# A change to a kernel

A Trainium2 kernel in Tile for eight cores. Each change is traced through the code before it is run; then its result is given, and at the end why.

## The inputs

From the reference program:

~~~python
D_MODEL = 1024
BATCH = 1
SEQ = 512
DEPTH = 1
CHUNK = 64
D_MIX = D_MODEL
D_LRU = D_MIX // 2
D_SGU = D_MIX - D_LRU
LRU_HEADS = 8
LRU_HEAD_DIM = D_LRU // LRU_HEADS
CONV_WIDTH = 4
LRU_C = 8.0
SGU_HEADS = 8
SGU_HEAD_DIM = D_SGU // SGU_HEADS
SGU_BLOCK = 128
N_GROUPS = 4
EXPERTS_PER_GROUP = 8
N_EXPERTS = N_GROUPS * EXPERTS_PER_GROUP
TOP_K = 2
D_EXPERT = D_MODEL // 2
MOE_BLOCK = 512
EPS = 1e-6
kernel_name = "hybrid_rglru_gmlp_hmoe_block"
_drawn_inputs = setup_float32
def setup_float32(seed: int = 0) -> dict:
    key = jax.random.key(0)
    ks = jax.random.split(key, 32)
    f32 = jnp.float32
    L = DEPTH
    nrm = lambda k, shape, scale: jax.random.normal(k, shape, f32) * scale
    gain = lambda k, shape: 1.0 + 0.01 * jax.random.normal(k, shape, f32)
    base = jax.random.uniform(ks[10], (L, D_LRU), f32, 0.9, 0.999) ** (1.0 / LRU_C)
    lru_lambda = jnp.log(base) - jnp.log1p(-base)
    return {
        "x": nrm(ks[0], (BATCH, SEQ, D_MODEL), 1.0),
        "c": nrm(ks[1], (BATCH, D_MODEL), 1.0),
        "ada_w": nrm(ks[2], (L, D_MODEL, 6 * D_MODEL), D_MODEL ** -0.5),
        "ada_b": nrm(ks[3], (L, 6 * D_MODEL), 0.01),
        "norm1_g": gain(ks[4], (L, D_MODEL)),
        "w_in": nrm(ks[5], (L, D_MODEL, 2 * D_MIX), D_MODEL ** -0.5),
        "conv_w": nrm(ks[6], (L, CONV_WIDTH, D_LRU), CONV_WIDTH ** -0.5),
        "conv_b": nrm(ks[7], (L, D_LRU), 0.01),
        "gate_a_w": nrm(ks[8], (L, LRU_HEADS, LRU_HEAD_DIM, LRU_HEAD_DIM), LRU_HEAD_DIM ** -0.5),
        "gate_a_b": nrm(ks[9], (L, D_LRU), 0.01),
        "gate_i_w": nrm(ks[11], (L, LRU_HEADS, LRU_HEAD_DIM, LRU_HEAD_DIM), LRU_HEAD_DIM ** -0.5),
        "gate_i_b": nrm(ks[12], (L, D_LRU), 0.01),
        "lru_lambda": lru_lambda,
        "sgu_ln_g": gain(ks[13], (L, D_SGU)),
        "sgu_ln_b": nrm(ks[14], (L, D_SGU), 0.01),
        "sgu_w": nrm(ks[15], (L, SGU_HEADS, SGU_BLOCK, SGU_BLOCK), SGU_BLOCK ** -0.5),
        "sgu_b": gain(ks[16], (L, SGU_HEADS, SGU_BLOCK)),
        "w_out": nrm(ks[17], (L, D_MIX, D_MODEL), D_MIX ** -0.5),
        "norm2_g": gain(ks[18], (L, D_MODEL)),
        "router_group_w": nrm(ks[19], (L, D_MODEL, N_GROUPS), D_MODEL ** -0.5),
        "router_group_b": nrm(ks[20], (L, N_GROUPS), 0.01),
        "router_expert_w": nrm(ks[21], (L, D_MODEL, N_EXPERTS), D_MODEL ** -0.5),
        "router_expert_b": nrm(ks[22], (L, N_EXPERTS), 0.01),
        "expert_w1": nrm(ks[23], (L, N_EXPERTS, D_MODEL, D_EXPERT), D_MODEL ** -0.5),
        "expert_w3": nrm(ks[24], (L, N_EXPERTS, D_MODEL, D_EXPERT), D_MODEL ** -0.5),
        "expert_w2": nrm(ks[25], (L, N_EXPERTS, D_EXPERT, D_MODEL), D_EXPERT ** -0.5),
        "final_g": gain(ks[26], (D_MODEL,)),
    }
def setup_float32(seed=0):
    import zlib
    import numpy as np
    out = dict(_drawn_inputs(seed))
    spreads = {}
    factors = {'norm1_g': 12.86,
     'conv_b': 28.624,
     'gate_a_b': 64.0,
     'gate_i_b': 195.792,
     'sgu_ln_g': 200.0,
     'sgu_ln_b': 200.0,
     'sgu_b': 64.0,
     'norm2_g': 35.219,
     'router_group_b': 29.417,
     'router_expert_b': 118.173,
     'final_g': 164.374}
    for name, (base, spread) in spreads.items():
        noise = np.random.default_rng([zlib.crc32(name.encode()), seed]).standard_normal(out[name].shape)
        drawn = base * np.exp(spread * noise) if base else spread * noise
        out[name] = __import__('jax').numpy.asarray(drawn.astype(out[name].dtype))
    for name, factor in factors.items():
        out[name] = (out[name] * factor).astype(out[name].dtype)
    return out
def setup_inputs():
    return {k: jnp.asarray(v).astype(jnp.bfloat16) for k, v in setup_float32(0).items()}
~~~

## The kernel

This version passes the check below. Parts that the changes do not touch are left out, as marked.

~~~python
import math
import concourse.bass as bass
from concourse import mybir
BF = mybir.dt.bfloat16
F32 = mybir.dt.float32
ACT = mybir.ActivationFunctionType
OP = mybir.AluOpType
AX = mybir.AxisListType
ENG = mybir.EngineType
EPS = 1e-6
CAP = 72
OFF = 128 - CAP
OV = 2 * CAP - 128
def input_shard_spec():
    ax = ("core_a", "core_b", "hbm")
    return {
        "expert_w1": (None, ax, None, None),
        "expert_w3": (None, ax, None, None),
        "expert_w2": (None, ax, None, None),
        "ada_w": (None, ax, None),
        "c": (None, ax),
        "gate_a_w": (None, ax, None, None),
        "gate_i_w": (None, ax, None, None),
        "sgu_w": (None, ax, None, None),
        "sgu_b": (None, ax, None),
        "conv_w": (None, None, ax),
        "conv_b": (None, ax),
        "gate_a_b": (None, ax),
        "gate_i_b": (None, ax),
        "lru_lambda": (None, ax),
        "sgu_ln_g": (None, ax),
        "sgu_ln_b": (None, ax),
    }
def kernel(tc, ins, outs):
    nc = tc.nc
    ins = {k: v[tuple(slice(None) for _ in v.shape)] for k, v in ins.items()}
    V, S, G, T = nc.vector, nc.scalar, nc.gpsimd, nc.tensor
    with tc.sbuf_pool(name="sb", bufs=1) as pool, tc.psum_pool(name="ps", bufs=8) as pp:
        def sb(name, shape, dt=F32, tag=None):
            return pool.tile(shape, dt, name=name, tag=tag or name)
        def bank(name, dt=F32):
            return pp.tile([128, 512 if dt == F32 else 1024], dt, name=name, tag="bank")
        loads = []
        def after(i, j):
            tc.add_manual_dep(i.ins, j.ins.name, mybir.DependencyInfo(mybir.DependencyClass.Sync, mybir.DependencyReason.DATA))
        def ld(out, in_, depth=None, eng=None):
            i = (eng or nc.sync).dma_start(out=out, in_=in_)
            if depth:
                if len(loads) >= depth:
                    after(i, loads[-depth])
                loads.append(i)
            return i
# ... lines 53 to 55 left out
        Yall = sb("Yall", [128, 8, 128], BF)
        h2a = [sb("h2a%d" % h, [128, 4, 512], BF) for h in range(2)]
        Wd = sb("Wd", [128, 4, 4])
        Yr = [sb("Yr%d" % h, [128, 4, 512], BF) for h in range(2)]
        outA_ = sb("outA", [128, 8, 512], BF)
        outA = [outA_[0:64], outA_[64:128]]
        with tc.collective(replica_groups=[list(range(8))],
                           shared_outs=[modA[:], modB[:], statA[:], Yall[:], h2a[0][:], h2a[1][:], Wd[:],
                                        Yr[0][:], Yr[1][:], outA_[:]],
                           sems=12) as cc, \
                tc.manual_schedule(engines={ENG.SP, ENG.PE, ENG.Activation, ENG.DVE, ENG.Pool}):
            def send(i, dst, src, rep=None, rea=None, sizes=None):
                kw = dict(repeat=rep) if rep else dict(rearrange=rea)
                if sizes:
                    kw["sizes"] = sizes
                return cc.remote_dma_broadcast_einops(dst, src, remote_sem=cc.sems[i], **kw)
            def got(i, inc, dst):
                cc.wait_inc(cc.sems[i], inc, acquire=[dst])
            ccol = sb("ccol", [128, 1], BF)
            ld(ccol[:], ins["c"].rearrange("a p -> p a"))
            ada = sb("ada", [128, 6144], BF)
            ld(ada[:, 0:2048], ins["ada_w"][0][:, 0:2048])
            pidS = nc.sync.partition_id()
            xt = sb("xt", [128, 4, 1024], BF)
            xv = ins["x"][0].rearrange("(n p) d -> p n d", p=128)
            ld(xt[:, 0:2], xv[:, 0:2])
            vecs = sb("vecs", [65, 128], BF)
            chv = sb("chv", [8, 64], BF)
# ... lines 84 to 88 left out
            def small():
                def l(out, in_):
                    ld(out, in_, eng=nc.scalar)
                l(vecs[0:48], ins["ada_b"][0].rearrange("(m p) -> m p", p=128))
                l(vecs[48:56], ins["norm1_g"][0].rearrange("(m p) -> m p", p=128))
                l(vecs[56:64], ins["norm2_g"][0].rearrange("(m p) -> m p", p=128))
                l(vecs[64:65], ins["sgu_b"][0])
            def small2():
                def l(out, in_):
                    ld(out, in_, eng=nc.gpsimd)
                l(chv[0:4], ins["conv_w"][0])
                for i, n in enumerate(("conv_b", "gate_a_b", "gate_i_b", "lru_lambda")):
                    l(chv[4 + i:5 + i], ins[n])
                l(gw[:, 0], ins["gate_a_w"][0, 0])
                l(gw[:, 1], ins["gate_i_w"][0, 0])
                l(sguw[:], ins["sgu_w"][0, 0])
                l(lngb[:, 0], ins["sgu_ln_g"].broadcast_to([128, 64]))
                l(lngb[:, 1], ins["sgu_ln_b"].broadcast_to([128, 64]))
                l(wr[:, :, 0:4], ins["router_group_w"][0].rearrange("(k p) g -> p k g", p=128))
                l(wr[:, :, 4:36], ins["router_expert_w"][0].rearrange("(k p) g -> p k g", p=128))
                l(rb[:, 0:4], ins["router_group_b"].broadcast_to([64, 4]))
                l(rb[:, 4:36], ins["router_expert_b"].broadcast_to([64, 32]))
            win = sb("win", [128, 8, 4, 64], BF)
            wv = ins["w_in"][0].rearrange("(k p) (q c) -> p k q c", p=128, q=4)
            lw = [ld(win[:, k], wv[:, k, :, bass.ds(pidS * 64, 64)]) for k in range(8)]
            ld(xt[:, 2:4], xv[:, 2:4])
            D = 4
            for i in range(4):
                ld(ada[:, 2048 + 1024 * i:3072 + 1024 * i], ins["ada_w"][0][:, 2048 + 1024 * i:3072 + 1024 * i], D)
            wout = sb("wout", [128, 8, 1024], BF)
            for rr in range(4):
                for h in range(2):
                    wo = ins["w_out"][0, 512 * h:512 * h + 512].rearrange("(r c) d -> c r d", c=64)
                    ld(wout[64 * h:64 * h + 64, 2 * rr:2 * rr + 2], wo[:, 2 * rr:2 * rr + 2], D)
            w1, w3, w2 = {}, {}, {}
            def loadw(e, tag1, tag3, gate=None):
                for dst, name, tag in ((w1, "w1", tag1), (w3, "w3", tag3)):
                    t = sb("%s_%d" % (name, e), [128, 8, 512], BF, tag=tag)
                    src = ins["expert_" + name][0, e].rearrange("(k p) f -> p k f", p=128)
                    for i in range(4):
                        ld(t[:, 2 * i:2 * i + 2], src[:, 2 * i:2 * i + 2], D)
                    dst[e] = t
            for e in range(3):
                loadw(e, "w1_%d" % e, "w3_%d" % e)
            wz = sb("wz", [128, 512], BF)
            V.memset(wz[:], 0.0)
            pw = bank("warm")
            def warm(n):
                for i in range(n):
                    T.matmul(pw[:], wz[:, 0:128], wz[:], start=True, stop=True)
            warm(8)
            S.preload_act_table_set("natural_log_exp_and_others")
            th = sb("th", [128, 1])
            S.activation(th[:], ccol[:], ACT.Exp, scale=-1.0)
            small()
            idf = sb("idf", [128, 128])
            G.memset(idf[:], 0.0)
            G.affine_select(out=idf[:], in_=idf[:], compare_op=OP.not_equal, fill=1.0, base=0,
                            pattern=[[-1, 128]], channel_multiplier=1)
            mh = sb("mh", [128, 4])
            V.memset(mh[:], -0.5)
            cst = sb("cst", [128, 2])
            V.memset(cst[:, 0:1], EPS)
            V.memset(cst[:, 1:2], 0.25)
            onesb = sb("onesb", [128, 128], BF)
            V.memset(onesb[:], 1.0)
            selw = sb("selw", [128, 112], BF)
            V.memset(selw[:], 0.0)
            psuv = bank("psuv")
            V.memset(psuv[:], 0.0)
            trib = sb("trib", [128, 128], BF)
            G.affine_select(out=trib[:], in_=onesb[:], compare_op=OP.is_gt, fill=0.0, base=0,
                            pattern=[[1, 128]], channel_multiplier=-1)
            iof = sb("iof", [128, 4, CAP], tag="P")
            iot = sb("iot", [128, 4, CAP], BF)
            iov = sb("iov", [128, 4, OV])
            for e in range(2):
                G.iota(iof[:, e::2], pattern=[[0, 2], [1 - 2 * e, CAP]], base=-256 + e * (CAP - 1), channel_multiplier=0, allow_small_or_imprecise_dtypes=True)
                G.iota(iov[:, e::2], pattern=[[0, 2], [1 - 2 * e, OV]], base=CAP - 1 if e else OFF, channel_multiplier=0, allow_small_or_imprecise_dtypes=True)
            G.tensor_copy(iot[:], iof[:])
            idb = sb("idb", [128, 128], BF)
            V.tensor_copy(idb[:], idf[:])
            sel16 = sb("sel16", [128, 16])
            V.tensor_reduce(out=sel16[:], in_=idf[:].rearrange("p (a b) -> p b a", b=16), axis=AX.X, op=OP.add)
            V.tensor_copy(selw[:, 48:64], sel16[:])
            V.tensor_scalar(th[:], th[:], 1.0, None, OP.add)
            V.reciprocal(th[:], th[:])
            cond2 = sb("cond2", [128, 2], BF)
            V.tensor_mul(cond2[:, 0:1], th[:], ccol[:])
            V.scalar_tensor_tensor(cond2[:, 1:2], th[:], ccol[:], cond2[:, 0:1], OP.mult, OP.subtract)
            psmA = bank("psmA")
            for m in range(16):
                im = T.matmul(psmA[:, 2 * m:2 * m + 2], ada[:, 128 * m:128 * m + 128], cond2[:], start=True, stop=True)
                if m == 0:
                    after(lw[2], im)
            partA = sb("partA", [128, 16])
            V.tensor_reduce(out=partA[:], in_=psmA[:, 0:32].rearrange("p (m t) -> p m t", t=2), axis=AX.X, op=OP.add)
            incA = send(0, modA[:], partA[:], rep="R p f -> S p R f")
            small2()
            warm(3)
            xT = sb("xT", [128, 8, 512], BF)
            ssq = sb("ssq", [128, 4])
            rstd = sb("rstd", [128, 4])
            junk = sb("junk", [128, 1024], BF)
            wp2 = sb("wp2", [128, 1024], BF, tag="hs")
            def turnx(nn, k, eng):
                pst = bank("pst", BF)
                for kk in range(2):
                    for n in range(2):
                        T.transpose(pst[:, 256 * kk + 128 * n:256 * kk + 128 * n + 128],
                                    xt[:, 2 * nn + n, 128 * (k + kk):128 * (k + kk) + 128], idb[:])
                eng(xT[:, k:k + 2, 256 * nn:256 * nn + 256], pst[:, 0:512].rearrange("p (a b) -> p a b", a=2))
            def ssqx(nn, n, eng):
                a = ssq[:, 2 * nn + n:2 * nn + n + 1]
                if eng is V:
                    V.scalar_tensor_tensor(wp2[:], xt[:, 2 * nn + n], 1.0, xt[:, 2 * nn + n], OP.mult, OP.mult, accum_out=a)
                else:
                    S.activation(junk[:], xt[:, 2 * nn + n], ACT.Square, accum_out=a)
            def rstdx(nn):
                r = rstd[:, 2 * nn:2 * nn + 2]
                S.activation(r, ssq[:, 2 * nn:2 * nn + 2], ACT.Ln, scale=1.0 / 1024, bias=cst[:, 0:1])
                S.activation(r, r, ACT.Exp, scale=-0.5)
            for k in range(0, 8, 2):
                turnx(0, k, V.tensor_copy if k != 2 else S.copy)
            ssqx(0, 0, S)
            ssqx(0, 1, S)
            psv = bank("psv", BF)
            T.transpose(psv[:, 0:65], vecs[:], idb[0:65, 0:65])
            cv = sb("cv", [128, 65])
            V.tensor_copy(cv[:], psv[:, 0:65])
            warm(4)
            psv2 = bank("psv2", BF)
            ch = sb("ch", [64, 8])
            winf = win[:].rearrange("p k q c -> p k (q c)")
# ... lines 223 to 226 left out
            got(0, incA, modA[:])
            V.tensor_reduce(out=mA[:], in_=modA[:].rearrange("p r f -> p f r"), axis=AX.X, op=OP.add)
            V.tensor_add(mA[:], mA[:], cv[:, 0:16])
            V.scalar_tensor_tensor(sg1[:], mA[:, 8:16], 1.0, cv[:, 48:56], OP.add, OP.mult)
            def hi(k):
                if k < 3:
                    V.tensor_scalar(wp[:, 0, k], winf[:, k], sg1[:, k:k + 1], None, OP.mult)
                else:
                    S.activation(wp[:, 0, k], winf[:, k], ACT.Copy, scale=sg1[:, k:k + 1])
            def lo(k):
                V.scalar_tensor_tensor(wp[:, 1, k], winf[:, k], sg1[:, k:k + 1], wp[:, 0, k], OP.mult, OP.subtract)
            def uvmm(k, ns):
                for n in ns:
                    for hl in range(2):
                        T.matmul(psuv[:, 128 * n:128 * n + 128], xT[:, k, 128 * n:128 * n + 128], wp[:, hl, k, 128:256],
                                 start=False, stop=(k == 7 and hl == 1), skip_group_check=True)
            psz = [bank("psz%d" % hf) for hf in range(2)]
            def zmm(k, hf):
                for hl in range(2):
                    T.matmul(psz[hf][:, 0:256], wp[:, hl, k, 0:128], xT[:, k, 256 * hf:256 * hf + 256],
                             start=(k == 0 and hl == 0), stop=(k == 7 and hl == 1))
            psR = bank("psR")
            Rb = sb("Rb", [128, 512])
            def rmm(hf):
                for n in (2 * hf, 2 * hf + 1):
                    T.matmul(psR[:, 128 * n:128 * n + 128], rstd[:, n:n + 1].broadcast_to([128, 128]), idf[:], start=True, stop=True)
            hi(0)
            hi(1)
# ... lines 255 to 261 left out
            for k in range(8):
# ... lines 263 to 269 left out
                if k == 5:
                    T.transpose(psv2[0:64, 0:8], chv[:], idb[0:8, 0:8])
            S.copy(Rb[:, 0:256], psR[:, 0:256])
            V.tensor_copy(ch[:], psv2[0:64, 0:8])
            nsp = sb("nsp", [64, 1])
# ... lines 275 to 279 left out
            ssqx(1, 1, V)
            psb2 = bank("psb2")
            for o in (0, 2):
                for k in range(8):
                    T.matmul(psb2[:, 128 + o:130 + o], winf[:, k, 64 * o:64 * o + 128], sh1[:, k], start=(k == 0), stop=(k == 7))
            rstdx(1)
            bch = sb("bch", [128, 4])
            V.tensor_reduce(out=bch[:, 0:2], in_=psb2[:, 128:132].rearrange("p (a b) -> p a b", a=2), axis=AX.X, op=OP.add)
            swk = sb("swk", [64, 1])
            V.tensor_reduce(out=swk[:], in_=ch[:, 0:4], axis=AX.X, op=OP.add)
            V.tensor_scalar(bch[:, 2:3], bch[:, 0:1], -1.0, None, OP.mult)
            cbias = sb("cbias", [64, 1])
# ... lines 292 to 301 left out
            xc = sb("xc", [64, 512])
# ... lines 303 to 308 left out
            Y = sb("Y", [128, 8, 128], BF)
            Yv = Y[:].rearrange("p s (h t) -> p s h t", h=2)
            H = [slice(0, 256), slice(256, 512)]
            def conv(hf):
                c, o = H[hf], 256 * hf
                V.tensor_mul(q[:, 3 + o:259 + o], psz[hf][:, 0:256], Rb[:, c])
                if hf == 0:
                    turnx(1, 0, S.copy)
                    turnx(1, 2, S.copy)
                S.activation(xc[:, c], q[0:64, 3 + o:259 + o], ACT.Identity, scale=ch[:, 3:4], bias=cbias[:])
                for k in range(3):
                    V.scalar_tensor_tensor(xc[:, c], q[0:64, o + k:o + k + 256], ch[:, k:k + 1], xc[:, c], OP.mult, OP.add)
            def geluz(hf):
                c, o = H[hf], 256 * hf
                S.activation(gg[:, c], q[64:128, 3 + o:259 + o], ACT.Gelu_apprx_tanh, bias=bch[64:128, 0:1])
            psgt = [None, None]
            def gatemm(hf):
                c = H[hf]
                psgt[hf] = bank("psgate")
                T.matmul(psgt[hf][0:64, 0:256], gw[:, 0], xcb[:, c], start=True, stop=True)
                T.matmul(psgt[hf][0:64, 256:512], gw[:, 1], xcb[:, c], start=True, stop=True)
            def gatetanh(hf):
                c = H[hf]
                S.activation(tr[:, c], psgt[hf][0:64, 0:256], ACT.Tanh, scale=0.5, bias=hb[:, 0:1])
                S.activation(ti[:, c], psgt[hf][0:64, 256:512], ACT.Tanh, scale=0.5, bias=hb[:, 1:2])
# ... lines 334 to 354 left out
            U, W = slice(0, 64), slice(64, 128)
# ... lines 356 to 453 left out
            mB = sb("mB", [128, 32])
# ... lines 455 to 463 left out
            for k in range(8):
                for hl in range(2):
                    T.matmul(psrb[0:64, 0:36], mBh[:, 8 + k, hl:hl + 1].broadcast_to([128, 64]), wr[:, k],
                             start=(k == 0 and hl == 0), stop=(k == 7 and hl == 1))
            rbias = sb("rbias", [64, 36])
            V.tensor_add(rbias[:], psrb[0:64, 0:36], rb[:])
# ... lines 470 to 475 left out
            h2 = [sb("h2_%d" % h, [64, 512], BF) for h in range(2)]
            psx = [bank("psx%d" % pc) for pc in range(4)]
            pslg = bank("pslg")
            psh = bank("psh", BF)
            for pc in range(4):
                for m in (2 * pc, 2 * pc + 1):
                    for r in range(8):
                        for hl in range(2):
                            T.matmul(psx[pc][:, 64 * (m % 2):64 * (m % 2) + 64], wout[:, r, 128 * m:128 * m + 128],
                                     Yall[:, r, 64 * hl:64 * hl + 64], start=(r == 0 and hl == 0), stop=(r == 7 and hl == 1))
            for pc in range(5):
                ms = slice(2 * pc, 2 * pc + 2)
                if pc < 4:
                    for m in (2 * pc, 2 * pc + 1):
                        V.scalar_tensor_tensor(x2T[:, m], psx[pc][:, 64 * (m % 2):64 * (m % 2) + 64], mB[:, m:m + 1], xTo[:, m], OP.mult, OP.add)
                    for m in (2 * pc, 2 * pc + 1):
                        S.activation(tb[:, 0, m], x2T[:, m], ACT.Copy, scale=sg2[:, m:m + 1])
                    S.activation(sq[:, ms], x2T[:, ms], ACT.Square)
                if pc:
                    for m in (2 * pc - 2, 2 * pc - 1):
                        V.scalar_tensor_tensor(tb[:, 1, m], x2T[:, m], sg2[:, m:m + 1], tb[:, 0, m], OP.mult, OP.subtract)
                if pc < 4:
                    G.tensor_copy(x2b[:, 0, ms], x2T[:, ms])
                    G.tensor_sub(x2b[:, 1, ms], x2T[:, ms], x2b[:, 0, ms])
            for pc in range(4):
                for m in range(2 * pc, 2 * pc + 2):
                    T.matmul(pslg[0:64, 64:65], sq[:, m], onesb[:, 0:1], start=(m == 0), stop=(m == 7), skip_group_check=True)
                for m in range(2 * pc, 2 * pc + 2):
                    T.transpose(psh[0:64, 128 * m:128 * m + 128], tb[:, 0, m], idb[:])
                for k in range(2 * pc, 2 * pc + 2):
                    for hl in range(2):
                        T.matmul(pslg[0:64, 0:36], tb[:, hl, k], wr[:, k], start=False, stop=(k == 7 and hl == 1), skip_group_check=True)
            rs2 = sb("rs2", [64, 1])
            S.activation(rs2[:], pslg[0:64, 64:65], ACT.Ln, scale=1.0 / 1024, bias=cst[0:64, 0:1])
            S.activation(rs2[:], rs2[:], ACT.Exp, scale=-0.5)
            lg = sb("lg", [64, 36])
            V.scalar_tensor_tensor(lg[:], pslg[0:64, 0:36], rs2[:], rbias[:], OP.mult, OP.add)
            iH = S.activation(h2[0][:], psh[0:64, 0:512], ACT.Copy, scale=rs2[:])
            incH = [None, None]
            incH[0] = send(4, h2a[0][:], h2[0][:], rep="R (j p) f -> S (R p) j f", sizes=dict(p=16))
            loadw(3, "xT", "xt")
            w2[2] = sb("w2_2", [128, 4, 1024], BF)
            w2[3] = sb("w2_3", [128, 4, 1024], BF)
            w2[0] = sb("w2_0", [128, 4, 1024], BF, tag="ada")
            w2[1] = sb("w2_1", [128, 4, 1024], BF, tag="wout")
            fg = sb("fg", [64, 1024], BF)
            ld(fg[:], ins["final_g"].unsqueeze(0).broadcast_to([64, 1024]))
            for h in range(2):
                for e in (2, 3, 0, 1):
                    src = ins["expert_w2"][0, e].rearrange("(k p) f -> p k f", p=128)
                    for i in range(2):
                        ld(w2[e][:, 2 * i:2 * i + 2, 512 * h:512 * h + 512], src[:, 2 * i:2 * i + 2, 512 * h:512 * h + 512], D)
            psf = [bank("psf%d" % h) for h in range(3)]
            gm = sb("gm", [64, 1])
            V.tensor_reduce(out=gm[:], in_=lg[:, 0:4], axis=AX.X, op=OP.max)
            gsel = sb("gsel", [64, 4])
            V.tensor_scalar(gsel[:], lg[:, 0:4], gm[:], 1.0, OP.is_ge, OP.subtract)
            ml = sb("ml", [64, 4, 8])
            V.scalar_tensor_tensor(ml[:], gsel[:].unsqueeze(2).broadcast_to([64, 4, 8]), 1e30,
                                   lg[:, 4:36].rearrange("p (g e) -> p g e", g=4), OP.mult, OP.add)
            mlf = ml[:].rearrange("p g e -> p (g e)")
            ngm = sb("ngm", [64, 1])
            V.tensor_scalar(ngm[:], gm[:], -1.0, None, OP.mult)
            t8 = sb("t8", [64, 8])
            V.max(t8[:], mlf)
            eg = sb("eg", [64, 4])
            den = sb("den", [64, 1])
            S.activation(eg[:], lg[:, 0:4], ACT.Exp, bias=ngm[:], accum_out=den[:])
            nt1 = sb("nt1", [64, 1])
            V.tensor_scalar(nt1[:], t8[:, 0:1], -1.0, None, OP.mult)
            ex = sb("ex", [64, 32])
            S.activation(ex[:], mlf, ACT.Exp, bias=nt1[:])
            e2 = sb("e2", [64, 1])
            V.scalar_tensor_tensor(ex[:], mlf, t8[:, 1:2], ex[:], OP.is_ge, OP.mult, accum_out=e2[:])
            V.tensor_mul(den[:], e2[:], den[:])
            V.reciprocal(den[:], den[:])
            Ws = sb("Ws", [64, 8, 4])
            iW = V.tensor_scalar(Ws[:], ex[:].rearrange("p (s e) -> p s e", s=8), den[:], None, OP.mult)
            incW = send(6, Wd[:], Ws[:], rea="R (j p) S f -> S (R p) j f", sizes=dict(p=16))
            S.activation(h2[1][:], psh[0:64, 512:1024], ACT.Copy, scale=rs2[:])
            incH[1] = send(5, h2a[1][:], h2[1][:], rep="R (j p) f -> S (R p) j f", sizes=dict(p=16))
            S.preload_act_table_set("silu_and_others")
            after(loads[41], iH)
            after(loads[42], iW)
            for m in range(8):
                for hl in range(2):
                    for rows, p in ((slice(0, 64), 0),) if m < 4 else ((slice(0, 32), 1), (slice(32, 64), 2)):
                        T.matmul(psf[p][rows, 128 * (m % 4):128 * (m % 4) + 128], x2b[:, hl, m, rows], idb[:], start=(m % 4 == 0 and hl == 0), stop=False, skip_group_check=True)
            warm(14)
            got(6, incW, Wd[:])
            Mb = sb("Mb", [128, 4, 4], BF)
            V.tensor_scalar(Mb[:], Wd[:], 0.0, None, OP.is_gt)
            psp = bank("psp")
            Mf = Mb[:].rearrange("p j e -> p (j e)")
            T.matmul(psp[:, 0:16], trib[:], Mf, start=True, stop=False, skip_group_check=True)
            for j in range(3):
                T.matmul(psp[:, 4 * j + 4:16].rearrange("p (a b) -> p a b", b=4), onesb[:],
                         Mb[:, j:j + 1].broadcast_to([128, 3 - j, 4]), start=False, stop=(j == 2), skip_group_check=True)
            for j in range(4):
                T.matmul(psp[:, 16:20], onesb[:], Mb[:, j], start=False, stop=(j == 3), skip_group_check=True)
            pos = sb("pos", [128, 4, 4], BF)
            posf = pos[:].rearrange("p j e -> p (j e)")
            V.scalar_tensor_tensor(posf, Mf, -256.0, psp[:, 0:16], OP.mult, OP.add)
            P = sb("P", [128, 4, 4, CAP], BF)
            for j in range(4):
                V.tensor_tensor(P[:, j], iot[:], pos[:, j].unsqueeze(2).broadcast_to([128, 4, CAP]), OP.is_equal)
            msk = sb("msk", [128, 4, OV], BF)
            V.tensor_tensor(msk[:], iov[:], psp[:, 16:20].unsqueeze(2).broadcast_to([128, 4, OV]), OP.is_lt)
            Pw = sb("Pw", [128, 4, 2, 128], BF, tag="win")
            Po = sb("Po", [128, 4, 2, OV], BF)
            for j in range(4):
                Pv = P[:, j].rearrange("p (a b) c -> p a b c", b=2)
                Wv = Wd[:, j].rearrange("p (a b) -> p a b", b=2)
                G.tensor_mul(Pw[:, j, :, 0:CAP], Pv[:, :, 0], Wv[:, :, 0:1].broadcast_to([128, 2, CAP]))
                G.tensor_mul(Pw[:, j, :, CAP:128], Pv[:, :, 1, OV:CAP], Wv[:, :, 1:2].broadcast_to([128, 2, CAP - OV]))
                G.tensor_mul(Po[:, j], Pv[:, :, 1, 0:OV], Wv[:, :, 1:2].broadcast_to([128, 2, OV]))
                G.tensor_add(Pw[:, j, :, OFF:CAP], Pw[:, j, :, OFF:CAP], Po[:, j])
            def win_(e):
                o = 128 * (e // 2) + OFF * (e % 2)
                return slice(o, o + CAP)
            XT = sb("XT", [128, 8, 256], BF, tag="wp")
            def gath(k, j, psg):
                for e in range(4):
                    T.matmul(psg[:, win_(e)], h2a[k // 4][:, j, 128 * (k % 4):128 * (k % 4) + 128], P[:, j, e],
                             start=(j == 0 and e == 0), stop=(j == 3), skip_group_check=True)
            def gout(k, psg):
                if k % 2:
                    V.tensor_scalar(XT[:, k], psg[:, 0:256], mB[:, 8 + k:9 + k], None, OP.add)
                else:
                    S.activation(XT[:, k], psg[:, 0:256], ACT.Identity, bias=mB[:, 8 + k:9 + k])
            got(4, incH[0], h2a[0][:])
            pg = [bank("psg") for k in range(4)]
            for j in range(4):
                for k in range(4):
                    gath(k, j, pg[k])
            for k in range(4):
                gout(k, pg[k])
            got(5, incH[1], h2a[1][:])
            for k in range(4, 8):
                psg = bank("psg")
                for j in range(4):
                    gath(k, j, psg)
                gout(k, psg)
            at = [sb("at%d" % e, [128, 4, CAP], BF) for e in range(4)]
            for e in range(4):
                ps1 = bank("ps1")
                ps3 = bank("ps3")
                for w, ps in ((w1, ps1), (w3, ps3)):
                    for fc in range(4):
                        for k in range(8):
                            T.matmul(ps[:, CAP * fc:CAP * fc + CAP], w[e][:, k, 128 * fc:128 * fc + 128], XT[:, k, win_(e)],
                                     start=(k == 0), stop=(k == 7))
                if e == 0:
                    PT = sb("PT", [128, 2, 512], BF, tag="gg")
                    for s in range(2):
                        psT = bank("psT", BF)
                        for j in range(4):
                            T.transpose(psT[:, 128 * j:128 * j + 128], Pw[:, j, s], idb[:])
                        S.copy(PT[:, s], psT[:, 0:512])
                sl = sb("sl%d" % (e % 2), [128, 4, CAP], tag="xc" if e % 2 else "q")
                S.activation(sl[:].rearrange("p a b -> p (a b)"), ps1[:, 0:4 * CAP], ACT.Silu)
                ov = slice(OFF, CAP) if e % 2 == 0 else slice(0, OV)
                V.tensor_mul(sl[:, :, ov], sl[:, :, ov], msk[:, e].unsqueeze(1).broadcast_to([128, 4, OV]))
                V.tensor_mul(at[e][:].rearrange("p a b -> p (a b)"), sl[:].rearrange("p a b -> p (a b)"), ps3[:, 0:4 * CAP])
            S.preload_act_table_set("natural_log_exp_and_others")
            yT = sb("yT", [128, 8, 256], BF, tag="w1_0")
            ye = sb("ye", [128, 2, 1024], BF, tag="w3_0")
            Yp = [sb("Yp%d" % h, [128, 4, 512], BF, tag="w%d_1" % (1 + 2 * h)) for h in range(2)]
            def down(ms):
                for m in ms:
                    ps2 = bank("ps2")
                    for e in range(4):
                        for fc in range(4):
                            T.matmul(ps2[:, win_(e)], w2[e][:, fc, 128 * m:128 * m + 128], at[e][:, fc],
                                     start=(e == 0 and fc == 0), stop=(fc == 3), skip_group_check=True)
                    if m % 2:
                        V.tensor_scalar(yT[:, m], ps2[:, 0:256], mB[:, 24 + m:25 + m], None, OP.mult)
                    else:
                        S.activation(yT[:, m], ps2[:, 0:256], ACT.Copy, scale=mB[:, 24 + m:25 + m])
            def turn(h):
                for s in range(2):
                    pst2 = bank("pst2", BF)
                    for m in range(4):
                        T.transpose(pst2[:, 128 * m:128 * m + 128], yT[:, 4 * h + m, 128 * s:128 * s + 128], idb[:])
                    (V.tensor_copy if s % 2 else S.copy)(ye[:, s, 512 * h:512 * h + 512], pst2[:, 0:512])
            incR = [None, None, None]
            def comb(h, js):
                for j in js:
                    psc = bank("psc")
                    for s in range(2):
                        T.matmul(psc[:], PT[:, s, 128 * j:128 * j + 128], ye[:, s, 512 * h:512 * h + 512], start=(s == 0), stop=(s == 1))
                    if j == 3 and h == 1:
                        V.tensor_copy(Yp[h][:, j, 0:256], psc[:, 0:256])
                        S.copy(Yp[h][:, j, 256:512], psc[:, 256:512])
                    else:
                        (V.tensor_copy if j % 2 else S.copy)(Yp[h][:, j], psc[:])
                    if h == 1 and j % 2:
                        i = j // 2
                        incR[1 + i] = send(8 + 3 * i, Yr[1][:, 2 * i:2 * i + 2], Yp[1][:, 2 * i:2 * i + 2], rea="R (S p) j f -> S (R p) j f", sizes=dict(p=16))
                if h == 0 and j == 3:
                    incR[0] = send(7, Yr[0][:], Yp[0][:], rea="R (S p) j f -> S (R p) j f", sizes=dict(p=16))
            down(range(6))
            turn(0)
            down(range(6, 8))
            comb(0, (0, 1))
            turn(1)
            comb(0, (2, 3))
            comb(1, range(4))
            fs = sb("fs", [64, 4])
            xo = sb("xo", [64, 512], tag="mul")
            ob = sb("ob", [128, 512], BF)
            got(7, incR[0], Yr[0][:])
            for j in range(4):
                T.matmul(psf[0][0:64], selw[:, 48 - 16 * j:112 - 16 * j], Yr[0][:, j], start=False, stop=(j == 3), skip_group_check=True)
            S.activation(junk[0:64, 0:512], psf[0][0:64], ACT.Square, accum_out=fs[:, 0:1])
            V.tensor_mul(xo[:], psf[0][0:64], fg[:, 0:512])
            V.tensor_scalar(fs[:, 1:2], fs[:, 0:1], 1.0 / 1024, EPS, OP.mult, OP.add)
            incO = []
            R2 = [slice(0, 32), slice(32, 64)]
            for i in range(2):
                got(8 + 3 * i, incR[1 + i], Yr[1][:, 2 * i:2 * i + 2])
                for j in range(2):
                    T.matmul(psf[1 + i][R2[i]], selw[:, 48 - 16 * j:80 - 16 * j], Yr[1][:, 2 * i + j], start=False, stop=(j == 1), skip_group_check=True)
            for i in range(2):
                rows = R2[i]
                S.activation(junk[rows, 0:512], psf[1 + i][rows], ACT.Square, accum_out=fs[rows, 2:3])
                S.activation(fs[rows, 2:3], fs[rows, 2:3], ACT.Ln, scale=1.0 / 1024, bias=fs[rows, 1:2])
                S.activation(fs[rows, 2:3], fs[rows, 2:3], ACT.Exp, scale=-0.5)
                if i:
                    S.activation(ob[64:96], xo[rows], ACT.Copy, scale=fs[rows, 2:3])
                V.scalar_tensor_tensor(ob[64 * i + 32:64 * i + 64], psf[1 + i][rows], fs[rows, 2:3], fg[rows, 512:1024], OP.mult, OP.mult)
                if not i:
# ... lines 708 to 710 left out
            for i in range(2):
                got(9 + i, incO[i], outA[i])
                for h in range(2):
                    nc.sync.dma_start(out=ov[i, h], in_=outA_[64 * i + 32 * h:64 * i + 32 * h + 32])
~~~

## The check

Each version is built for the chip and then run in the instruction-level simulator with its race detector on. The run must end, and the outputs must be finite and agree with the reference within bounds. A version can fail by a data race, a semaphore race, a deadlock, NaN or inf, wrong values, a read of memory that it has not written, or a refusal by the build. The simulator fills memory that was never written with NaN and refuses most reads of bytes that still belong to an earlier tile. Tile gives a tile its slot at its first write; tiles of one tag take their slots in the order in which the code first writes them, while other ready work may be reordered; a deadlock over slots is found when the kernel is built.

## Change 1, to the kernel above

~~~diff
--- before.py
+++ after.py
@@ -11,6 +11,7 @@
 CAP = 72
 OFF = 128 - CAP
 OV = 2 * CAP - 128
+LIM = CAP
 def input_shard_spec():
     ax = ("core_a", "core_b", "hbm")
     return {
@@ -166,6 +167,10 @@
                 G.iota(iof[:, e::2], pattern=[[0, 2], [1 - 2 * e, CAP]], base=-256 + e * (CAP - 1), channel_multiplier=0, allow_small_or_imprecise_dtypes=True)
                 G.iota(iov[:, e::2], pattern=[[0, 2], [1 - 2 * e, OV]], base=CAP - 1 if e else OFF, channel_multiplier=0, allow_small_or_imprecise_dtypes=True)
             G.tensor_copy(iot[:], iof[:])
+            io8 = sb("io8", [1, 8])
+            G.iota(io8[:], pattern=[[64, 8]], base=0, channel_multiplier=0, allow_small_or_imprecise_dtypes=True)
+            one8 = sb("one8", [1, 8])
+            V.memset(one8[:], 1.0)
             idb = sb("idb", [128, 128], BF)
             V.tensor_copy(idb[:], idf[:])
             sel16 = sb("sel16", [128, 16])
@@ -581,11 +586,28 @@
                 V.tensor_tensor(P[:, j], iot[:], pos[:, j].unsqueeze(2).broadcast_to([128, 4, CAP]), OP.is_equal)
             msk = sb("msk", [128, 4, OV], BF)
             V.tensor_tensor(msk[:], iov[:], psp[:, 16:20].unsqueeze(2).broadcast_to([128, 4, OV]), OP.is_lt)
+            cnt = sb("cnt", [128, 20])
+            V.tensor_copy(cnt[:], psp[:, 0:20])
+            lim = sb("lim", [128, 4])
+            for e in range(2):
+                V.tensor_scalar(lim[:, e::2], cnt[:, 17 - e:20:2], float(CAP), -1.0, OP.min, OP.mult)
+            V.tensor_scalar(lim[:], lim[:], 128.0, float(LIM), OP.add, OP.min)
+            kept = sb("kept", [128, 4, 4])
+            V.tensor_tensor(kept[:], cnt[:, 0:16].rearrange("p (j e) -> p j e", j=4), lim[:].unsqueeze(1).broadcast_to([128, 4, 4]), OP.is_lt)
+            Wm = sb("Wm", [128, 4, 4])
+            V.tensor_mul(Wm[:], Wd[:], kept[:])
+            over = sb("over", [128, 4])
+            V.tensor_sub(over[:], cnt[:, 16:20], lim[:])
+            nrf = sb("nrf", [1, 2])
+            V.tensor_reduce(out=nrf[:, 0:1], in_=over[0:1], axis=AX.X, op=OP.max)
+            V.scalar_tensor_tensor(io8[:], io8[:], nrf[:, 0:1], one8[:], OP.is_lt, OP.mult, accum_out=nrf[:, 1:2])
+            nri = sb("nri", [1, 1], mybir.dt.int32)
+            V.tensor_copy(nri[:], nrf[:, 1:2])
             Pw = sb("Pw", [128, 4, 2, 128], BF, tag="win")
             Po = sb("Po", [128, 4, 2, OV], BF)
             for j in range(4):
                 Pv = P[:, j].rearrange("p (a b) c -> p a b c", b=2)
-                Wv = Wd[:, j].rearrange("p (a b) -> p a b", b=2)
+                Wv = Wm[:, j].rearrange("p (a b) -> p a b", b=2)
                 G.tensor_mul(Pw[:, j, :, 0:CAP], Pv[:, :, 0], Wv[:, :, 0:1].broadcast_to([128, 2, CAP]))
                 G.tensor_mul(Pw[:, j, :, CAP:128], Pv[:, :, 1, OV:CAP], Wv[:, :, 1:2].broadcast_to([128, 2, CAP - OV]))
                 G.tensor_mul(Po[:, j], Pv[:, :, 1, 0:OV], Wv[:, :, 1:2].broadcast_to([128, 2, OV]))
@@ -637,9 +659,77 @@
                 ov = slice(OFF, CAP) if e % 2 == 0 else slice(0, OV)
                 V.tensor_mul(sl[:, :, ov], sl[:, :, ov], msk[:, e].unsqueeze(1).broadcast_to([128, 4, OV]))
                 V.tensor_mul(at[e][:].rearrange("p a b -> p (a b)"), sl[:].rearrange("p a b -> p (a b)"), ps3[:, 0:4 * CAP])
+            Yov = sb("Yov", [128, 4, 1024], BF, tag="w3_0")
+            for j in range(4):
+                G.memset(Yov[:, j], 0.0)
+            nr = nc.values_load(nri[0:1, 0:1], engines=(ENG.DVE, ENG.PE, ENG.Activation, ENG.Pool, ENG.SP), min_val=0, max_val=8)
+            with tc.If(nr > 0):
+                posx = sb("posx", [128, 4, 4])
+                io64 = sb("io64", [128, 64], tag="iov")
+                G.iota(io64[:], pattern=[[1, 64]], base=0, channel_multiplier=0, allow_small_or_imprecise_dtypes=True)
+                V.tensor_scalar(posx[:], Wd[:], 0.0, 1e6, OP.is_gt, OP.mult)
+                V.tensor_add(posx[:], posx[:], cnt[:, 0:16].rearrange("p (j e) -> p j e", j=4))
+                V.tensor_sub(posx[:], posx[:], lim[:].unsqueeze(1).broadcast_to([128, 4, 4]))
+                V.tensor_scalar(posx[:], posx[:], 1e6, None, OP.subtract)
+                fA = sb("fA", [128, 4096], BF, tag="xt")
+                fB = sb("fB", [128, 4096], BF, tag="w1_0")
+                PTf = sb("PTf", [128, 2, 512], BF, tag="w1_1")
+                wf = [sb("wf%d" % i, [128, 4096], BF, tag=t) for i, t in enumerate(("w1_2", "w3_2", "xT"))]
+                XTf = fA[:, 0:2048].rearrange("p (k c) -> p k c", k=8)
+                yTf = fA[:, 2048:4096].rearrange("p (k c) -> p k c", k=8)
+                yef = fB[:, 0:2048].rearrange("p (s d) -> p s d", s=2)
+                Pf = fB[:, 2048:3072].rearrange("p (j c) -> p j c", j=4)
+                Pwf = fB[:, 3072:4096].rearrange("p (j c) -> p j c", j=4)
+                pf, pf1, pf3 = (bank("fb%d" % i) for i in range(3))
+                pt = bank("fbt", BF)
+                slf = sb("slf", [128, 256], tag="q")
+                atf = sb("atf", [128, 256], BF, tag="xc")
+                with tc.For_i(0, nr, 1):
+                    for j in range(4):
+                        V.tensor_tensor(Pf[:, j].rearrange("p (e c) -> p e c", e=4), io64[:].unsqueeze(1).broadcast_to([128, 4, 64]),
+                                        posx[:, j].unsqueeze(2).broadcast_to([128, 4, 64]), OP.is_equal)
+                        V.tensor_tensor(Pwf[:, j].rearrange("p (e c) -> p e c", e=4), Pf[:, j].rearrange("p (e c) -> p e c", e=4),
+                                        Wd[:, j].unsqueeze(2).broadcast_to([128, 4, 64]), OP.mult)
+                    V.tensor_scalar(posx[:], posx[:], 64.0, None, OP.subtract)
+                    for k in range(8):
+                        for j in range(4):
+                            T.matmul(pf[:, 0:256], h2a[k // 4][:, j, 128 * (k % 4):128 * (k % 4) + 128], Pf[:, j], start=(j == 0), stop=(j == 3))
+                        V.tensor_scalar(XTf[:, k], pf[:, 0:256], mB[:, 8 + k:9 + k], None, OP.add)
+                    for e in range(4):
+                        nc.sync.dma_start(out=wf[0][:].rearrange("p (k f) -> p k f", k=8), in_=ins["expert_w1"][0, e].rearrange("(k p) f -> p k f", p=128))
+                        nc.sync.dma_start(out=wf[1][:].rearrange("p (k f) -> p k f", k=8), in_=ins["expert_w3"][0, e].rearrange("(k p) f -> p k f", p=128))
+                        nc.sync.dma_start(out=wf[2][:].rearrange("p (k f) -> p k f", k=4), in_=ins["expert_w2"][0, e].rearrange("(k p) f -> p k f", p=128))
+                        for w, ps in ((wf[0], pf1), (wf[1], pf3)):
+                            for fc in range(4):
+                                for k in range(8):
+                                    T.matmul(ps[:, 64 * fc:64 * fc + 64], w[:, 512 * k + 128 * fc:512 * k + 128 * fc + 128], XTf[:, k, 64 * e:64 * e + 64],
+                                             start=(k == 0), stop=(k == 7))
+                        S.activation(slf[:], pf1[:, 0:256], ACT.Silu)
+                        V.tensor_mul(atf[:], slf[:], pf3[:, 0:256])
+                        for m in range(8):
+                            pf2 = pf
+                            for fc in range(4):
+                                T.matmul(pf2[:, 0:64], wf[2][:, 1024 * fc + 128 * m:1024 * fc + 128 * m + 128], atf[:, 64 * fc:64 * fc + 64],
+                                         start=(fc == 0), stop=(fc == 3))
+                            V.tensor_scalar(yTf[:, m, 64 * e:64 * e + 64], pf2[:, 0:64], mB[:, 24 + m:25 + m], None, OP.mult)
+                    for s in range(2):
+                        for h in range(2):
+                            for m in range(4):
+                                T.transpose(pt[:, 128 * m:128 * m + 128], yTf[:, 4 * h + m, 128 * s:128 * s + 128], idb[:])
+                            V.tensor_copy(yef[:, s, 512 * h:512 * h + 512], pt[:, 0:512])
+                        for j in range(4):
+                            T.transpose(pt[:, 128 * j:128 * j + 128], Pwf[:, j, 128 * s:128 * s + 128], idb[:])
+                        V.tensor_copy(PTf[:, s], pt[:, 0:512])
+                    for j in range(4):
+                        for h in range(2):
+                            pc = pf
+                            for s in range(2):
+                                T.matmul(pc[:], PTf[:, s, 128 * j:128 * j + 128], yef[:, s, 512 * h:512 * h + 512], start=(s == 0), stop=(s == 1))
+                            V.tensor_add(Yov[:, j, 512 * h:512 * h + 512], Yov[:, j, 512 * h:512 * h + 512], pc[:])
             S.preload_act_table_set("natural_log_exp_and_others")
-            yT = sb("yT", [128, 8, 256], BF, tag="w1_0")
-            ye = sb("ye", [128, 2, 1024], BF, tag="w3_0")
+            yy = sb("yy", [128, 4096], BF, tag="w1_0")
+            yT = yy[:, 0:2048].rearrange("p (k c) -> p k c", k=8)
+            ye = yy[:, 2048:4096].rearrange("p (s d) -> p s d", s=2)
             Yp = [sb("Yp%d" % h, [128, 4, 512], BF, tag="w%d_1" % (1 + 2 * h)) for h in range(2)]
             def down(ms):
                 for m in ms:
@@ -657,18 +747,14 @@
                     pst2 = bank("pst2", BF)
                     for m in range(4):
                         T.transpose(pst2[:, 128 * m:128 * m + 128], yT[:, 4 * h + m, 128 * s:128 * s + 128], idb[:])
-                    (V.tensor_copy if s % 2 else S.copy)(ye[:, s, 512 * h:512 * h + 512], pst2[:, 0:512])
+                    (V.tensor_copy if s % 2 and not h else S.copy)(ye[:, s, 512 * h:512 * h + 512], pst2[:, 0:512])
             incR = [None, None, None]
             def comb(h, js):
                 for j in js:
                     psc = bank("psc")
                     for s in range(2):
                         T.matmul(psc[:], PT[:, s, 128 * j:128 * j + 128], ye[:, s, 512 * h:512 * h + 512], start=(s == 0), stop=(s == 1))
-                    if j == 3 and h == 1:
-                        V.tensor_copy(Yp[h][:, j, 0:256], psc[:, 0:256])
-                        S.copy(Yp[h][:, j, 256:512], psc[:, 256:512])
-                    else:
-                        (V.tensor_copy if j % 2 else S.copy)(Yp[h][:, j], psc[:])
+                    V.tensor_add(Yp[h][:, j], psc[:], Yov[:, j, 512 * h:512 * h + 512])
                     if h == 1 and j % 2:
                         i = j // 2
                         incR[1 + i] = send(8 + 3 * i, Yr[1][:, 2 * i:2 * i + 2], Yp[1][:, 2 * i:2 * i + 2], rea="R (S p) j f -> S (R p) j f", sizes=dict(p=16))
~~~

### Trace

1. The hunks in order.
   - `LIM = CAP` = 72.
   - Constants `io8` and `one8`, both [1,8] F32.
   - After `msk`: `cnt`, `lim`, `kept`, `Wm`, `over`, `nrf`, `nri`. `Pw` and `Po` take weights from `Wm` where they took `Wd`.
   - After the expert loop: `Yov` (tag w3_0), `values_load`, and a `tc.If` holding a `tc.For_i`. The If uses tags iov, xt, w1_0, w1_1, w1_2, w3_2, xT, q and xc, plus four banks.
   - `yT` and `ye` become views of one tile `yy` (tag w1_0).
   - `turn(1)` copies on Scalar only.
   - `comb` replaces its copies by `V.tensor_add(Yp, psc, Yov)`.

2. Constants. `G.iota(io8[:], pattern=[[64, 8]])` writes 0, 64, ..., 448 on partition 0, and `V.memset(one8[:], 1.0)` fills the other. Both are SBUF and both are fully written. The first reader is the `scalar_tensor_tensor` much later, which Tile orders behind the Pool write. This closes.

3. Which columns feed `lim`? `psp[:, 0:16]` holds the exclusive ranks and `psp[:, 16:20]` the totals, and `cnt` copies all 20 columns.
   - For e = 0, `cnt[:, 17:20:2]` is columns 17 and 19, the totals of experts 1 and 3, written to `lim[:, 0::2]`.
   - For e = 1, `cnt[:, 16:20:2]` is columns 16 and 18, written to `lim[:, 1::2]`.
   - Each is min(partner, 72) times -1, then +128, then capped at 72. With partner 50, lim = min(78, 72) = 72. With partner 72 or more, lim = 56.
   - Shapes are [128,2] on both sides. The index pairing is right.

4. Does `kept` remove a weight that the passing version needed? The pair shares 128 columns: `win_(0)` = 0..71, `win_(1)` = 56..127, with the odd expert's slots reversed. A token of rank r in expert 0 sits in column r, and in expert 1 in column 127 - r.
   - With totals a, b and a + b <= 128, both at most 72, lim of a is at least a, so every selected rank passes and `Wm` equals `Wd`.
   - With totals 72 and 60, lim is 68 and 56. Expert 1's live slots 56..59 land in columns 71..68, and expert 0 keeps 0..67. No kept column carries two tokens.
   - Unselected tokens have `Wd` 0, so their `kept` value is irrelevant.
   - The ordinary path keeps its values where nothing overflows. Where something does, dropped tokens have rank >= lim.

5. Trip count. `over` = total - lim, and its maximum on partition 0 goes to `nrf[:, 0:1]`. All partitions hold equal totals, because `onesb` is the stationary operand.
   - `io8 < over` times 1, summed by `accum_out`, gives the number of r with 64r < over.
   - Over = 0 or negative gives 0; over = 1 gives 1; over = 64 gives 1; over = 65 gives 2; the largest, 512 - 56 = 456, gives 8, which matches `max_val=8`.
   - The scalar `nrf[:, 0:1]` and the accumulator `nrf[:, 1:2]` are different columns. The Trainium skill's Vector page warns that a scalar read just behind its writer is stale without a semaphore; Tile emits the waits, since both accesses are recorded on `nrf`.
   - `nri` is an int32 copy of an exact small integer, written before `values_load` reads it. This closes.

6. Fallback ranks. `posx` = 1e6·selected + rank - lim - 1e6. Selected gives rank - lim, exact in fp32 since 1e6 + 512 < 2^24. Unselected lies near -1e6 and never equals 0..63. Kept tokens are negative and match nothing. Trip 0 takes excess 0..63. The subtract of 64 after the `Pf` loop moves to 64..127, and the last trip (7) takes 448..511. Kept and fallback sets are disjoint and complete.

7. Loop body shapes. `Pf` is [128,4,256] over `fB` 2048..3071, `Pwf` 3072..4095, `yef` 0..2047; `XTf` and `yTf` split `fA`.
   - `wf[0]`, `wf[1]` are indexed 512k + 128fc, with maximum 3584 + 384 + 128 = 4096. `wf[2]` is indexed 1024fc + 128m, with maximum 3072 + 896 + 128 = 4096.
   - `pf` is reused between the loop's gather, down and combine matmuls; each matmul group starts with `start=True` and is drained by Vector before the next group, ordered by Tile. Sequential groups within `pf1` clear only bits of finished regions, which keep their data.
   - Every `tensor_tensor` has at most one PSUM input. `V.tensor_mul(atf, slf, pf3)` has one. Legal.

8. Slots. `fB` (w1_0), `fA` (xt, held by `w3_3`), `wf` (w1_2, w3_2, xT held by `w1_3`) and `PTf` (w1_1) follow tiles whose last reads are the expert matmuls, all before the If. `yy` on w1_0 comes after `fB`, and `Yp[0]` on w1_1 after `PTf`, in code order. `slf` follows `sl0` (e = 2) and `atf` follows `sl1` (e = 3), both consumed. `io64` on iov is 256 bytes, like `iov` (4·16·4), read last by `msk`. `Yov` on w3_0 needs only expert 0's matmuls. No later holder is waited on by an earlier one.

9. Banks. `psf` holds 3 of 8 to the end. `pw` was last written by `warm(14)`. The If needs 4, making 7, after `ps1`, `ps3`, `psT` drain. No cycle over slots.

10. Untaken branch. If nr = 0, is anything read unwritten? `fA`, `fB`, `wf`, `PTf` are read only inside the If, behind writes there. `Yov` is zeroed by four `G.memset` before the branch, covering [128,4,1024], so `comb` reads zeros. `yT` and `ye` are written by `down` and `turn` before use.

11. `comb` adds PSUM `psc` and SBUF `Yov` into bf16 `Yp`, one PSUM input on Vector. The send's source now has a single writing engine; its increments and `got` targets are unchanged. The branch contains no send and no `got`, so cores that branch differently do not unbalance the collective semaphores. Table sets: the If uses Silu before the preload of the log set, so the set is right.

12. Space grows by under 1 KiB of small tiles, with the large ones on existing tags. `ye` merged into `yy` fits 8192 bytes exactly.

13. Weighing: no fault follows from the printed lines. The riskiest new access is `comb`'s read of `Yov` past a conditional writer, closed by `G.memset(Yov[:, j], 0.0)` before the If. What remains open is the builder's handling of a runtime If and loop inside the manual schedule. The forecast is a pass.

Verdict before the run: it passes the check (chance of passing: 73 in 100).

### Result

The version passed the check.

## Why change 1 passed

A near version deadlocked:

~~~text
concourse.bass_interp.DeadlockException: Deadlock detected!
Tile pf_1600 (needed by I-1563, BassTileConditionalBlock from kernel.py::666) is waiting for a slot of tag 'bank' of pool 'ps' (bufs=8); only 3 of that tag's slots are held (by psf0_976, psf1_977, psf2_978), but this control-flow block can't start until as many are free as its body uses.
If the tiles on a line above must be live at the same time, raise bufs= for their tag or give some of them another tag.
Core 0, ins I-2192, InstLoadActFuncSet from kernel.py::731 deadlocked waiting for instruction I-1563, BassTileConditionalBlock from kernel.py::666 to start in instruction I-2192
[cut]
~~~

From that version to this one:

~~~diff
--- before.py
+++ after.py
@@ -681,4 +681,6 @@
                 Pf = fB[:, 2048:3072].rearrange("p (j c) -> p j c", j=4)
                 Pwf = fB[:, 3072:4096].rearrange("p (j c) -> p j c", j=4)
+                pf, pf1, pf3 = (bank("fb%d" % i) for i in range(3))
+                pt = bank("fbt", BF)
                 slf = sb("slf", [128, 256], tag="q")
                 atf = sb("atf", [128, 256], BF, tag="xc")
@@ -691,5 +693,4 @@
                     V.tensor_scalar(posx[:], posx[:], 64.0, None, OP.subtract)
                     for k in range(8):
-                        pf = bank("pf")
                         for j in range(4):
                             T.matmul(pf[:, 0:256], h2a[k // 4][:, j, 128 * (k % 4):128 * (k % 4) + 128], Pf[:, j], start=(j == 0), stop=(j == 3))
@@ -699,5 +700,4 @@
                         nc.sync.dma_start(out=wf[1][:].rearrange("p (k f) -> p k f", k=8), in_=ins["expert_w3"][0, e].rearrange("(k p) f -> p k f", p=128))
                         nc.sync.dma_start(out=wf[2][:].rearrange("p (k f) -> p k f", k=4), in_=ins["expert_w2"][0, e].rearrange("(k p) f -> p k f", p=128))
-                        pf1, pf3 = bank("pf1"), bank("pf3")
                         for w, ps in ((wf[0], pf1), (wf[1], pf3)):
                             for fc in range(4):
@@ -708,5 +708,5 @@
                         V.tensor_mul(atf[:], slf[:], pf3[:, 0:256])
                         for m in range(8):
-                            pf2 = bank("pf2")
+                            pf2 = pf
                             for fc in range(4):
                                 T.matmul(pf2[:, 0:64], wf[2][:, 1024 * fc + 128 * m:1024 * fc + 128 * m + 128], atf[:, 64 * fc:64 * fc + 64],
@@ -715,9 +715,7 @@
                     for s in range(2):
                         for h in range(2):
-                            pt = bank("ptf", BF)
                             for m in range(4):
                                 T.transpose(pt[:, 128 * m:128 * m + 128], yTf[:, 4 * h + m, 128 * s:128 * s + 128], idb[:])
                             V.tensor_copy(yef[:, s, 512 * h:512 * h + 512], pt[:, 0:512])
-                        pt = bank("ptf", BF)
                         for j in range(4):
                             T.transpose(pt[:, 128 * j:128 * j + 128], Pwf[:, j, 128 * s:128 * s + 128], idb[:])
@@ -725,5 +723,5 @@
                     for j in range(4):
                         for h in range(2):
-                            pc = bank("pcf")
+                            pc = pf
                             for s in range(2):
                                 T.matmul(pc[:], PTf[:, s, 128 * j:128 * j + 128], yef[:, s, 512 * h:512 * h + 512], start=(s == 0), stop=(s == 1))
~~~

The easiest place to break is the bank count at the conditional block. `pp` has `bufs=8` under one tag, `bank`. `psf0`, `psf1` and `psf2` are written before the block and still read by the output stage after it, so they cannot be released first.

The message states the rule: a control-flow block cannot start until as many slots are free as its body uses. Here the tiles are created once, by `pf, pf1, pf3 = (bank("fb%d" % i) for i in range(3))` and `pt = bank("fbt", BF)`. The body therefore uses four slots, and 3 + 4 = 7 fits in 8. `pf2 = pf` and `pc = pf` share those banks in turn, with Tile ordering each drain before the next write.

The near version made a new tile at each use. The loop body traces 8 `pf`, 8 `pf1`/`pf3`, 32 `pf2`, 6 `ptf` and 8 `pcf` calls, 62 in all. With only the three `psf` banks held, the message has `pf_1600` waiting, so five free slots were too few. The demand itself is not printed; it was more than five. The table load I-2192 then waits for block I-1563, which cannot start. Tile found this while building, so no program existed.

With no trip taken, `comb` is safe because `G.memset(Yov[:, j], 0.0)` stands before the block.

On a chip. No chip run of this version is shown, and a pass in the simulator leaves that open.

The trace in hindsight. The forecast was right. Step 9 decided it: three `psf` banks plus four make seven of eight. It gave the count but not the rule by which the block here needs all its body's `bank` slots free before it starts; the near version's message supplies that. Recounted: the `lim` values 72 and 56, the eight trips for an excess of 456, the 4096 end indices, and the small tiles at 380 bytes before padding all hold. The result settles step 13's doubt whether the builder accepts this `tc.If` and `tc.For_i` inside the manual schedule. Whether any core took the branch in the test is not printed, so the loop's values (steps 6 and 7) stand on the trace alone.

To carry over. When PSUM tiles are added inside a Tile conditional or loop, add the slots that the whole body uses to those that other tiles hold across the block, and compare the sum with `bufs`. Drains between successive tiles in the body did not let the near version start.
